# A change to a kernel

A Trainium2 kernel in raw Bass. Each change is traced through the code before it is run; then its result is given, and at the end why.

## The inputs

From the reference program:

~~~python
D_MODEL = 2048
BATCH = 1
SEQ = 256
DEPTH = 1
ATT_HEAD_DIM = 128
ATT_HEADS_PER_GROUP = 8
DILATION_GROUPS = ((128, 1), (512, 4), (2048, 16))
N_ATT_GROUPS = len(DILATION_GROUPS)
ATT_GROUP_WIDTH = ATT_HEADS_PER_GROUP * ATT_HEAD_DIM
ROPE_DIM = ATT_HEAD_DIM // 4
ROPE_THETA = 500000.0
ATT_BLOCK = 128
RET_HEADS = 8
RET_QK_DIM = D_MODEL // 16
RET_V_DIM = 2 * RET_QK_DIM
RET_CHUNK = 128
RET_ROT_BASE = 10000.0
N_EXPERT_GROUPS = 4
EXPERTS_PER_GROUP = 8
N_EXPERTS = N_EXPERT_GROUPS * EXPERTS_PER_GROUP
TOP_K = 2
EXPERT_HIDDEN = D_MODEL // 4
MOE_BLOCK = 128
ALPHA = (2.0 * DEPTH) ** 0.25
BETA = (8.0 * DEPTH) ** -0.25
LN_EPS = 1e-5
NEG_INF = -1e30
IN_SPLITS = (N_ATT_GROUPS * ATT_GROUP_WIDTH,) * 3 + (RET_HEADS * RET_QK_DIM,) * 2 + (RET_HEADS * RET_V_DIM,) * 2 + (D_MODEL,) * 2
IN_WIDTH = sum(IN_SPLITS)
kernel_name = "hybrid_dilated_attn_retention_hmoe_deepnorm"
_drawn_inputs = setup_inputs
def setup_inputs(seed: int = 0) -> dict:
    key = jax.random.key(seed)
    ks = jax.random.split(key, 17)
    f32 = jnp.float32
    L, D = DEPTH, D_MODEL
    nrm = lambda k, shape, scale: jax.random.normal(k, shape, f32) * scale
    return {
        "x": nrm(ks[0], (BATCH, SEQ, D), 1.0),
        "positions": jnp.broadcast_to(jnp.arange(SEQ, dtype=jnp.int32), (BATCH, SEQ)),
        "w_in": nrm(ks[1], (L, D, IN_WIDTH), D ** -0.5),
        "w_branch_attn": nrm(ks[2], (L, ATT_GROUP_WIDTH, D), ATT_GROUP_WIDTH ** -0.5),
        "w_branch_ret": nrm(ks[3], (L, RET_HEADS * RET_V_DIM, D), (RET_HEADS * RET_V_DIM) ** -0.5),
        "w_out": nrm(ks[4], (L, D, D), BETA * D ** -0.5),
        "ln1_scale": 1.0 + nrm(ks[5], (L, D), 0.02),
        "ln1_bias": nrm(ks[6], (L, D), 0.02),
        "w_group_router": nrm(ks[7], (L, D, N_EXPERT_GROUPS), D ** -0.5),
        "b_group_router": nrm(ks[8], (L, N_EXPERT_GROUPS), 0.01),
        "w_expert_router": nrm(ks[9], (L, N_EXPERT_GROUPS, D, EXPERTS_PER_GROUP), D ** -0.5),
        "b_expert_router": nrm(ks[10], (L, N_EXPERT_GROUPS, EXPERTS_PER_GROUP), 0.01),
        "w_expert_gate": nrm(ks[11], (L, N_EXPERTS, D, EXPERT_HIDDEN), D ** -0.5),
        "w_expert_up": nrm(ks[12], (L, N_EXPERTS, D, EXPERT_HIDDEN), D ** -0.5),
        "w_expert_down": nrm(ks[13], (L, N_EXPERTS, EXPERT_HIDDEN, D), BETA * EXPERT_HIDDEN ** -0.5),
        "ln2_scale": 1.0 + nrm(ks[14], (L, D), 0.02),
        "ln2_bias": nrm(ks[15], (L, D), 0.02),
    }
def setup_inputs(seed=0):
    import zlib
    import numpy as np
    out = dict(_drawn_inputs(seed))
    spreads = {}
    factors = {'b_group_router': 18.636, 'b_expert_router': 8.0, 'ln2_scale': 7.768, 'ln2_bias': 7.664}
    for name, (base, spread) in spreads.items():
        noise = np.random.default_rng([zlib.crc32(name.encode()), seed]).standard_normal(out[name].shape)
        drawn = base * np.exp(spread * noise) if base else spread * noise
        out[name] = __import__('jax').numpy.asarray(drawn.astype(out[name].dtype))
    for name, factor in factors.items():
        out[name] = (out[name] * factor).astype(out[name].dtype)
    return out
~~~

## The kernel

This version passes the check below. Parts that the changes do not touch are left out, as marked.

~~~python
import math
from contextlib import ExitStack
import numpy as np
import concourse.bass as bass
from concourse import mybir
F32 = mybir.dt.float32
F32R = mybir.dt.float32r
I32 = mybir.dt.int32
ALU = mybir.AluOpType
ACT = mybir.ActivationFunctionType
AX_X = mybir.AxisListType.X
P = 128
SEQ = 256
TOK = SEQ // P
D = 2048
KD = D // P
CH = 512
# ... lines 18 to 27 left out
NE, NGRP, EPG = 32, 4, 8
HID = 512
KH = HID // P
ROWS = 64
ASSIGN = SEQ * 2
MORE = ASSIGN // ROWS
# ... lines 34 to 89 left out
KQ = 8
UNITS = 6
GU = 4
KB2 = KH // (UNITS - GU)
QS = KD // KQ
WR_LOADS = QS * (1 + NGRP) + 4
# ... lines 96 to 109 left out
C_END = C_MASK + KEYS
# ... lines 111 to 118 left out
def constants():
    t = np.arange(P)
    first = np.zeros((P, C_END), np.float32)
    col = C_MASK
    for tile in range(TOK):
        q = tile * P + t[:, None]
        k = np.arange((tile + 1) * P)[None, :]
        for window, dilation in GROUPS:
            ok = (k <= q) & (q - k <= window) & ((q - k) % dilation == 0)
            first[:, col:col + k.size] = np.where(ok, 0.0, NEG)
            col += k.size
    first[:, C_ID:C_ID + P] = np.eye(P)
    first[:, C_TRI:C_TRI + P] = t[:, None] <= t[None, :]
    inv_a = 500000.0 ** (-np.arange(0, 2 * ROT_A, 2) / (2 * ROT_A))
    inv_r = 10000.0 ** (-np.linspace(0.0, 1.0, ROT_R))
    first[:, C_INV:C_INV + NI] = np.concatenate([inv_a, inv_r])
    gamma = 1.0 - 2.0 ** (-5.0 - np.arange(HEADS))
    n = (np.arange(TOK)[None, :] * P + t[:, None]).astype(np.float64)
    for half in range(2):
        for tile in range(TOK):
            for h in range(HH):
                at = (half * TOK + tile) * HH + h
                g = gamma[half * HH + h]
                first[:, C_QS + at] = g ** n[:, tile]
                first[:, C_KS + at] = g ** -n[:, tile] * DH ** -0.5
# ... lines 144 to 149 left out
    route[:, R_ROW] = t % ROWS
    route[:, R_ID:R_ID + P] = np.eye(P)
    return first, route
def build(nc, x, positions, w_in, w_branch_attn, w_branch_ret, w_out, ln1_scale, ln1_bias,
# ... lines 154 to 157 left out
    def at(name, kb, shape, dtype=F32):
# ... lines 159 to 213 left out
    Z = at("Z", 180, [TOK, D])
    XC = at("XC", 176, [TOK, CH])
    W = at("W", 80, [UNITS, 8 * CH])
# ... lines 217 to 219 left out
    XT = at("XT", 0, [KD, ASSIGN + ROWS])
# ... lines 221 to 269 left out
    ITAB = small("ITAB", [2 * MORE + 1 + NE], I32)
    XE = at("XE", 36, [KD, ROWS])
    TG = at("TG", 40, [HID])
    SG = at("SG", 42, [HID])
    HB = at("HB", 44, [HID])
    HT = at("HT", 46, [KH, ROWS])
    YH = at("YH", 48, [2 * CH], F32R)
    YL = at("YL", 72, [2 * CH], F32R)
# ... lines 278 to 283 left out
    HITW = at("HITW", 70, [2, SEQ])
    GS = at("GS", 76, [SEQ], F32R)
    YPR = at("YPR", 176, [2 * SEQ])
    WTR = at("WTR", 178, [2 * SEQ])
    BS2 = at("BS2", 78, [TOK, 4, 6])
    MV2 = at("MV2", 78.5, [TOK, 2])
# ... lines 290 to 292 left out
    WROW = at("WROW", 78.9, [1])
    PS = ctx.enter_context(nc.psum_tensor("PS", [P, 8, CH], F32))
# ... lines 295 to 297 left out
    def sem(name):
        return ctx.enter_context(nc.semaphore(name))
    raw_landed = [sem(f"raw_landed{i}") for i in range(RING)]
    hi_done, lo_done, tile_used = sem("hi_done"), sem("lo_done"), sem("tile_used")
    sums_read = sem("sums_read")
    x_landed = [sem(f"x_landed{q}") for q in range(4)]
    pos_landed, c_landed, m_landed = sem("pos_landed"), sem("c_landed"), sem("m_landed")
    x_turned, x_high, x_low, red_done, trig_done = (sem("x_turned"), sem("x_high"), sem("x_low"),
                                                    sem("red_done"), sem("trig_done"))
    nat_ready, rotated, g_used = sem("nat_ready"), sem("rotated"), sem("g_used")
    turned, turn_read = sem("turned"), sem("turn_read")
    scored, masked, exped = sem("scored"), sem("masked"), sem("exped")
    p_turned, pt_act, pt_dve, o_done, o_norm = (sem("p_turned"), sem("pt_act"), sem("pt_dve"),
                                                sem("o_done"), sem("o_norm"))
    r_scored, r_masked, r_done, r_stats, r_rstd, r_norm, r_turned, r_read = (
        sem("r_scored"), sem("r_masked"), sem("r_done"), sem("r_stats"), sem("r_rstd"),
        sem("r_norm"), sem("r_turned"), sem("r_read"))
    b_high, b_low, m_ready, m_turned, m_read = (sem("b_high"), sem("b_low"), sem("m_ready"),
                                                sem("m_turned"), sem("m_read"))
    y_read, xc_landed, z_done = sem("y_read"), sem("xc_landed"), sem("z_done")
    m_high, m_low = sem("m_high"), sem("m_low")
    rc_landed, wr_landed, ln_stats, ln_rstd, nmr_ready, zn_dve, zn_act = (
        sem("rc_landed"), sem("wr_landed"), sem("ln_stats"), sem("ln_rstd"), sem("nmr_ready"),
        sem("zn_dve"), sem("zn_act"))
    z_high, z_low, z_turned, x1_act, x1_dve, logits, lt_read, lt_turned = (
        sem("z_high"), sem("z_low"), sem("z_turned"), sem("x1_act"), sem("x1_dve"), sem("logits"),
        sem("lt_read"), sem("lt_turned"))
    placed, counts_read, diag_ready, row_sums, row_read = (sem("placed"), sem("counts_read"),
                                                           sem("diag_ready"), sem("row_sums"),
                                                           sem("row_read"))
    g_max, g_exp, v_diff, v_exp, assigned, counted, val_ready, row_done, table_ready = (
        sem("g_max"), sem("g_exp"), sem("v_diff"), sem("v_exp"), sem("assigned"), sem("counted"),
# ... lines 330 to 337 stand in the diff
    s1_landed, s2_landed, scaled, c_stats, c_rstd, rows_done, stored = (
        sem("s1_landed"), sem("s2_landed"), sem("scaled"), sem("c_stats"), sem("c_rstd"),
        sem("rows_done"), sem("stored"))
    x_rows = x.rearrange("b (t p) d -> p (b t) d", p=P)
    out_rows = out.rearrange("b (t p) d -> p (b t) d", p=P)
    w_in_k = w_in.rearrange("l (k p) n -> p (l k) n", p=P)
    w_a_k = w_branch_attn.rearrange("l (k p) n -> p (l k) n", p=P)
    w_r_k = w_branch_ret.rearrange("l (k p) n -> p (l k) n", p=P)
    w_o_k = w_out.rearrange("l (k p) n -> p (l k) n", p=P)
    gate_w = w_expert_gate.rearrange("l e (j p k) h -> p (l e) j (k h)", p=P, k=KQ)
    up_w = w_expert_up.rearrange("l e (j p k) h -> p (l e) j (k h)", p=P, k=KQ)
    down_w = w_expert_down.rearrange("l e (p u b) d -> p (l e) u (b d)", u=UNITS - GU, b=KB2)
    def channels(row, k):
        return row.rearrange("p (j c k) -> p j k c", j=QS, k=KQ)[:, k // KQ, k % KQ]
    def turn_index(kind, a, t=0):
        return next(n for n, (_, kd, b, u) in enumerate(TURNS) if (kd, b, u) == (kind, a, t))
    def load_tile(eng, tile, i, src):
        eng.wait_ge(lo_done, tile + 1)
        eng.dma_start(RAW[:, i % RING], src).then_inc(raw_landed[i % RING], 16)
    def split_high(act, tile, i, turn):
        act.wait_ge(raw_landed[i % RING], (turn + i // RING) * 16 + 16)
        act.wait_ge(tile_used, tile + 1)
        act.activation(WH[:, i % RING], RAW[:, i % RING], ACT.Copy).then_inc(hi_done, 1)
    def split_low(dve, tile, i):
        dve.wait_ge(hi_done, tile + 1)
        dve.tensor_tensor(WL[:, i % RING], RAW[:, i % RING], WH[:, i % RING].bitcast(F32),
                          ALU.subtract).then_inc(lo_done, 1)
    def multiply_tile(pe, tile, i, high, low, k0, bank, first, last):
        pe.wait_ge(lo_done, tile + RING + 1)
        for j in range(KT):
            for t in range(TOK):
                hs, ls = (s[:, k0 + j, t * P:(t + 1) * P] for s in (high, low))
                wh, wl = WH[:, i % RING, j], WL[:, i % RING, j]
                end = last and j == KT - 1
                pe.matmul(PS[:, bank + t], hs, wh, start=first and j == 0, stop=False)
                pe.matmul(PS[:, bank + t], hs, wl, start=False, stop=False)
                mm = pe.matmul(PS[:, bank + t], ls, wh, start=False, stop=end)
        mm.then_inc(tile_used, 1)
        return mm
    block = ctx.enter_context(nc.Block())
    @block.sync
    def _(sp):
        def load_x(q):
            sp.dma_start(XN[:, :, q * CH:(q + 1) * CH], x_rows[:, :, q * CH:(q + 1) * CH]).then_inc(x_landed[q], 16)
        sp.sem_inc(lo_done, RING)
        sp.dma_start(CST[:, 0:C_FIRST], consts[:, 0:C_FIRST]).then_inc(c_landed, 16)
        for half in range(2):
            for c, (_, _, col, step) in enumerate(CHUNKS):
                for i in range(TPC):
                    load_tile(sp, half * TILES + c * TPC + i, i,
                              w_in_k[:, KT * i:KT * i + KT, half * step + col:half * step + col + CH])
                    if half == 0 and c == 0:
                        if i < 4:
                            load_x(i)
                        if i == 3:
                            sp.dma_start(POSI[:], positions.rearrange("b (t p) -> p (b t)", p=P),
                                         allow_slow_non_contiguous=True).then_inc(pos_landed, 16)
# ... lines 395 to 410 stand in the diff
            load_tile(sp, T2 + n, n, (w_a_k if a else w_r_k)[:, KT * i:KT * i + KT, j * CH:(j + 1) * CH])
            if n in EARLY:
                if EARLY[n] == 0:
                    sp.wait_ge(y_read, 4)
                else:
                    sp.wait_ge(tile_used, T2 + RING)
                load_slot(0, 0, EARLY[n])
        for n in range(OUT):
            j, i = divmod(n, TPC)
            load_tile(sp, T3 + n, n, w_o_k[:, KT * i:KT * i + KT, j * CH:(j + 1) * CH])
            if n == 12:
                sp.wait_ge(m_low, KD)
                sp.dma_start(XC[:], x_rows[:, :, 0:CH]).then_inc(xc_landed, 16)
            if i == TPC - 2 and j:
                sp.wait_ge(z_done, j)
                sp.dma_start(XC[:], x_rows[:, :, j * CH:(j + 1) * CH]).then_inc(xc_landed, 16)
            if n == 11:
                sp.wait_ge(y_read, 8)
                sp.wait_ge(m_turned, 8)
                sp.dma_start(RC[:], route_consts).then_inc(rc_landed, 16)
                for j in range(QS):
                    ks = slice(KQ * j, KQ * j + KQ)
                    sp.dma_start(WR[:, ks, 0:NGRP],
                                 w_group_router.rearrange("l (j p k) g -> p (l j) k g", p=P, k=KQ)[:, j],
                                 allow_slow_non_contiguous=True).then_inc(wr_landed, 16)
                    for g in range(NGRP):
                        sp.dma_start(WR[:, ks, NGRP + EPG * g:NGRP + EPG * g + EPG],
                                     w_expert_router[:, g].rearrange("l (j p k) e -> p (l j) k e", p=P, k=KQ)[:, j],
                                     allow_slow_non_contiguous=True).then_inc(wr_landed, 16)
                for m, v in enumerate((ln1_scale, ln1_bias)):
                    sp.dma_start(LSB[:, m].rearrange("p (j k) -> p j k", k=KQ),
                                 v.rearrange("l (j p k) -> p (l j) k", p=P, k=KQ),
                                 allow_slow_non_contiguous=True).then_inc(wr_landed, 16)
                sp.dma_start(BR_B[:, 0:NGRP], b_group_router.broadcast_to((P, NGRP))).then_inc(wr_landed, 16)
                sp.dma_start(BR_B[:, NGRP:NGRP + NE], b_expert_router.rearrange("l g e -> l (g e)")
                             .broadcast_to((P, NE))).then_inc(wr_landed, 16)
            if n in LATE:
                if n == 10:
                    sp.wait_ge(y_read, 8)
                load_slot(0, 0, LATE[n])
# ... lines 451 to 458 stand in the diff
        sp.wait_ge(table_ready, 1)
        n_more = sp.value_load(ITAB[0:1, 2 * MORE:2 * MORE + 1], min_val=0, max_val=MORE)
        with sp.If(n_more > 0):
# ... lines 462 to 468 stand in the diff
            sp.dma_start(out_rows[:, t, c0:c0 + 2 * CH], Z[:, t, c0:c0 + 2 * CH]).then_inc(stored, 16)
        sp.wait_ge(stored, 16 * 2 * TOK)
# ... lines 471 to 477 stand in the diff
                pe.wait_ge(x_landed[b // 2], 16)
            if b >= X_BANKS:
                pe.wait_ge(x_low, b - X_BANKS + 1)
            for k in (2 * b, 2 * b + 1):
                for t in range(TOK):
                    c0 = (k % 2) * SEQ + t * P
                    mm = pe.transpose(PS[:, 2 + b % X_BANKS, c0:c0 + P], XN[:, t, k * P:(k + 1) * P], ident)
            mm.then_inc(x_turned, 1)
        turn_x(0)
        turn_x(1)
        def chunk_read(half, c):
            if c in NATS:
                pe.wait_ge(nat_ready, half * len(NATS) + NATS.index(c) + 1)
            else:
                pe.wait_ge(sums_read, half * NP + PLAIN.index(c) + 2)
        def att_scores(half, h):
            pe.wait_ge(turn_read, half * NT + turn_index("chunk", 2 * NG - 1, 1) + 2)
            if h:
                pe.wait_ge(o_norm, half * HH + h)
            for t in range(TOK):
                n = (t + 1) * P
                for g in range(NG):
                    dst = PS[:, S0, g * P:g * P + n] if t == 0 else (
                        PS[:, S1:S2 + 1].rearrange("p b n -> p (b n)")[:, g * n:(g + 1) * n])
                    mm = pe.matmul(dst, QT[:, g, h, t * P:(t + 1) * P], KTT[:, g, h, 0:n],
                                   start=True, stop=True)
            mm.then_inc(scored, 1)
        def att_turn(half, h):
# ... lines 506 to 641 left out
        for b in range(8):
            pe.wait_ge(zn_dve, 2 * (b // 4) + 2)
            pe.wait_ge(zn_act, 2 * (b // 4) + 2)
            for k in (2 * b, 2 * b + 1):
                for t in range(TOK):
                    c0 = (k % 2) * SEQ + t * P
                    mm = pe.transpose(PS[:, b, c0:c0 + P], channels(Z[:, t], k), rid)
# ... lines 649 to 658 left out
                               RC[p0:p0 + NR, R_ID + p0:R_ID + p0 + NR], start=True, stop=True)
        mm.then_inc(lt_turned, 1)
        pe.wait_ge(assigned, 1)
        pe.matmul(PS[:, 1, PL:PL + 2 * NE], upper, AC[:].rearrange("p t e -> p (t e)"), start=True, stop=False)
        pe.matmul(PS[:, 1, PL + NE:PL + 2 * NE], ones, AC[:, 0], start=False, stop=False)
        pe.matmul(PS[:, 1, PL:PL + 2 * NE], ones, CUM[:].rearrange("p t e -> p (t e)"), start=False,
                  stop=True).then_inc(placed, 1)
        pe.matmul(PS[:, 7, PST:PST + NE], ones, CUM[:, 0], start=True, stop=True)
        pe.matmul(PS[:, 7, PNS:PNS + NE], ones, AC[:, 0], start=True, stop=False)
        pe.matmul(PS[:, 7, PNS:PNS + NE], ones, AC[:, 1], start=False, stop=True).then_inc(counted, 1)
        def sort_rows(k):
            bank = 2 + k % 6
            if k >= 6:
                pe.wait_ge(xt_stored, k - 5)
            elif bank == 7:
                pe.wait_ge(counts_read, 1)
            for t in range(TOK):
                if k == 0:
                    pe.wait_ge(sel_ready, t + 1)
                    pe.wait_ge(z_low, t + 1)
                for part in (ZH, ZL):
                    mm = pe.matmul(PS[:, bank], channels(part[:, t], k), SEL[:, t],
                                   start=t == 0 and part is ZH, stop=t == 1 and part is ZL)
            mm.then_inc(xt_sums, 1)
        def gate_up(item, q, rows):
            for m in range(2):
                pe.wait_ge(w_landed[2 * q + m], item * 16 + 16)
            for j in range(KQ):
                k = KQ * q + j
# ... lines 688 to 695 stand in the diff
                mm = pe.transpose(PS[:, 1, b * ROWS:(b + 1) * ROWS],
# ... lines 697 to 704 stand in the diff
                    for m in range(2):
                        col = (b % KB2) * D + (2 * m + n) * CH
                        mm = pe.matmul(PS[m * ROWS:(m + 1) * ROWS, 2 + n], HT[:, b],
# ... lines 708 to 727 stand in the diff
                sort_rows(2 * c + 1)
            if c in (4, 8):
                pe.wait_ge(xt_stored, 2 * c)
                gate_up(0, c // 4 - 1, XT)
            if c in (5, 6):
                pe.wait_ge(diag_ready, 1)
                if c == 6:
                    pe.wait_ge(row_read, 1)
                pe.matmul(PS[:, 1], ones, DIAG[:, c - 5].rearrange("p a n -> p (a n)"), start=True,
                          stop=True).then_inc(row_sums, 1)
            if c == 7:
                pe.wait_ge(row_read, 2)
                pe.wait_ge(val_ready, 1)
                pe.matmul(PS[0:1, 1, 0:MORE], VAL[:, 0:1], rid[:, 0:MORE], start=True, stop=True)
# ... lines 742 to 762 stand in the diff
        act.sem_inc(sums_read, 1)
        act.sem_inc(turn_read, 1)
        def high_x(b):
            act.wait_ge(x_turned, b + 1)
            act.activation(XH[:, 2 * b:2 * b + 2].rearrange("p k n -> p (k n)"), PS[:, 2 + b % X_BANKS],
                           ACT.Copy).then_inc(x_high, 1)
        def read_chunk(half, c):
            kind, g, _, _ = CHUNKS[c]
            act.wait_ge(tile_used, half * TILES + TPC * (c + 1) + RING)
            src = PS[:, pair(half, c):pair(half, c) + 2]
            if c in NATS:
                before = [d for d in NATS if d < c]
                if before and before[-1] in ROTS:
                    act.wait_ge(turned, half * NT + turn_index("chunk", before[-1], 1) + 1)
                elif before:
                    act.wait_ge(g_used, half * len(GRS) + GRS.index(before[-1]) + 1)
                if kind == "gr":
                    act.activation(TH[:], src, ACT.Tanh, scale=0.5)
                act.activation(NAT[:], src, ACT.Copy).then_inc(nat_ready, 1)
            elif kind == "va":
                act.activation(VA[:, g], src, ACT.Copy).then_inc(sums_read, 1)
            elif kind == "vr":
                act.activation(VR[:, g], src, ACT.Copy).then_inc(sums_read, 1)
            else:
                dst = GT[:, half:half + 1, g // 2, :, (g % 2) * CH:(g % 2 + 1) * CH]
                act.activation(dst.rearrange("p o t n -> p (o t) n"), src, ACT.Tanh,
                               scale=0.5).then_inc(sums_read, 1)
        def read_turn(half, n, kind, a, t):
# ... lines 791 to 875 left out
            if n in M_PAIRS:
                merged_high(M_PAIRS[n])
        act.wait_ge(nmr_ready, 1)
        for j in range(4):
            cols = slice(j * CH, (j + 1) * CH)
            act.activation(Z[:, 1, cols], Z[:, 1, cols], ACT.Identity, bias=NMR[:, 1:2],
                           scale=RSTD1[:, 1:2]).then_inc(zn_act, 1)
        act.wait_ge(wr_landed, 16 * WR_LOADS)
        for b in range(0, 8, 2):
            act.wait_ge(z_turned, b + 1)
            for k in (2 * b, 2 * b + 1):
                mm = act.activation(X1T[:, k], PS[:, b, (k % 2) * SEQ:(k % 2 + 1) * SEQ], ACT.Identity,
                                    bias=LSB[:, 1, k:k + 1], scale=LSB[:, 0, k:k + 1])
            mm.then_inc(x1_act, 1)
        act.wait_ge(zn_dve, 4)
        act.wait_ge(zn_act, 4)
        for t in range(TOK):
            act.activation(ZH[:, t], Z[:, t], ACT.Copy).then_inc(z_high, 1)
        act.wait_ge(logits, 1)
        for p0 in (0, 64):
            act.activation(LTS[p0:p0 + NGRP + NE], PS[p0:p0 + NGRP + NE, 0, 0:SEQ], ACT.Copy).then_inc(lt_read, 1)
        act.wait_ge(g_max, 1)
        act.activation(G4[:], G4[:], ACT.Exp).then_inc(g_exp, 1)
        act.wait_ge(v_diff, 1)
        act.activation(V2[:], V2[:], ACT.Exp).then_inc(v_exp, 1)
        for k in range(KD):
            act.wait_ge(xt_sums, k + 1)
            if k == 6:
# ... lines 904 to 927 stand in the diff
            if part == 0:
                dve.wait_ge(c_landed, 16)
                dve.wait_ge(pos_landed, 16)
                dve.tensor_copy(POSF[:], POSI[:])
                dve.memset(HALFN[:], -0.5)
                dve.drain()
                for t in range(TOK):
                    dve.tensor_scalar(ANG[:, t], CST[:, C_INV:C_INV + NI], POSF[:, t:t + 1], None, ALU.mult)
                dve.drain()
                for f, quarter in ((0, 0.25), (1, 0.0)):
                    dve.tensor_scalar(TURN[:, f], ANG[:], 1.0 / (2 * math.pi), quarter, ALU.mult, ALU.add)
            c1 = 6.28125
            c2 = float(np.float32(math.floor((2 * math.pi - c1) * 2 ** 21) / 2 ** 21))
            c3 = 2 * math.pi - c1 - c2
            if part == 1:
                whole = 1.5 * 2.0 ** 23
                dve.tensor_scalar(TURN[:], TURN[:], whole, whole, ALU.add, ALU.subtract)
                dve.drain()
                for f in range(2):
                    dve.scalar_tensor_tensor(RED[:, f], TURN[:, f], -c1, ANG[:], ALU.mult, ALU.add)
                dve.drain()
                dve.scalar_tensor_tensor(RED[:], TURN[:], -c2, RED[:], ALU.mult, ALU.add)
            if part == 2:
                dve.scalar_tensor_tensor(RED[:], TURN[:], -c3, RED[:], ALU.mult, ALU.add)
                dve.drain()
                dve.tensor_scalar(RED[:, 0], RED[:, 0], math.pi / 2, None, ALU.add)
                dve.drain()
                dve.tensor_scalar(RED[:], RED[:], 3.1415925, -3.1415925, ALU.min, ALU.max).then_inc(red_done, 1)
# ... lines 956 to 1026 left out
        def ret_norm(half, h):
            dve.wait_ge(r_done, half * HH + h + 1)
            for t in range(TOK):
                dve.bn_stats(BST[:, t], PS[:, S1, t * RV:(t + 1) * RV])
            dve.drain()
            for t in range(TOK):
                last = dve.bn_aggr(MV[:, t], BST[:, t])
# ... lines 1034 to 1104 left out
        def residual(j):
# ... lines 1106 to 1109 left out
            dve.scalar_tensor_tensor(Z[:, :, j * CH:(j + 1) * CH], XC[:], ALPHA,
                                     PS[:, out_pair(j):out_pair(j) + 2], ALU.mult, ALU.add).then_inc(z_done, 1)
            dve.drain()
            for t in range(TOK):
                dve.bn_stats(BS1[:, t, j], Z[:, t, j * CH:(j + 1) * CH])
# ... lines 1115 to 1130 left out
        for t in range(TOK):
            last = dve.bn_aggr(MV1[:, t], BS1[:, t].rearrange("p j s -> p (j s)"))
# ... lines 1133 to 1135 left out
        for j in range(4):
            cols = slice(j * CH, (j + 1) * CH)
            dve.tensor_scalar(Z[:, 0, cols], Z[:, 0, cols], MV1[:, 0, 0:1], RSTD1[:, 0:1], ALU.subtract,
# ... lines 1139 to 1147 left out
        def low_half(t):
            dve.wait_ge(z_high, t + 1)
            dve.tensor_tensor(ZL[:, t], Z[:, t], ZH[:, t].bitcast(F32), ALU.subtract).then_inc(z_low, 1)
# ... lines 1151 to 1156 left out
        def first_max(vals, n, top, index, tmp):
            dve.tensor_reduce(top, vals, AX_X, ALU.max)
# ... lines 1159 to 1163 left out
            dve.tensor_reduce(index, tmp, AX_X, ALU.min)
# ... lines 1165 to 1199 left out
        def pick(dst, src):
# ... lines 1201 to 1203 left out
            dve.tensor_reduce(dst[:].rearrange("p n t -> p (n t)"),
                              PICK[:].rearrange("p n t e -> p (n t) e"), AX_X, ALU.add)
# ... lines 1206 to 1218 left out
        for t in range(TOK):
            dve.scalar_tensor_tensor(Z[:, t], Z[:, t], ALPHA, S1B[:], ALU.mult, ALU.mult)
        dve.drain()
        for t in range(TOK):
            last = dve.scalar_tensor_tensor(Z[:, t], B1B[:], ALPHA, Z[:, t], ALU.mult, ALU.add)
# ... lines 1224 to 1226 left out
        dve.tensor_reduce(GSUM[:], G4[:], AX_X, ALU.add)
# ... lines 1228 to 1252 left out
        dve.tensor_scalar(NOV[:], NS[:], float(ROWS), None, ALU.is_gt)
        dve.drain()
        for b in range(2, SEQ // ROWS):
            dve.scalar_tensor_tensor(NOV[:], NS[:], float(b * ROWS), NOV[:], ALU.is_gt, ALU.add)
# ... lines 1257 to 1259 left out
        dve.tensor_scalar(BLK[:], RANK[:], float(ROWS), None, ALU.is_ge)
# ... lines 1261 to 1268 left out
        dve.scalar_tensor_tensor(BLK[:], BLK[:], float(ROWS), RANK[:], ALU.mult, ALU.add)
# ... lines 1270 to 1273 left out
            for n in range(2):
                for t in range(TOK):
                    last = dve.tensor_scalar(DIAG[:, f, TOK * n + t], ident, v[:, n, t:t + 1], None, ALU.mult)
        last.then_inc(diag_ready, 1)
        pidx = RC[:, R_P:R_P + 1]
        dve.tensor_scalar(PA[:], OVS[:], pidx, None, ALU.is_le)
        dve.tensor_scalar(PB[:], OVE[:], pidx, None, ALU.is_gt)
        dve.drain()
        dve.tensor_tensor(PA[:], PA[:], PB[:], ALU.mult)
        dve.drain()
        dve.tensor_tensor(PB[:], PA[:], RC[:, R_E:R_E + NE], ALU.mult)
        dve.drain()
        dve.tensor_reduce(VAL[:, 0:1], PB[:], AX_X, ALU.add)
        dve.drain()
        dve.tensor_scalar(PB[:], OVS[:], pidx, -1.0, ALU.subtract, ALU.add)
        dve.drain()
        dve.scalar_tensor_tensor(PB[:], PB[:], -float(ROWS), START[:], ALU.mult, ALU.add)
        dve.drain()
        dve.tensor_tensor(PB[:], PB[:], PA[:], ALU.mult)
        dve.drain()
        dve.tensor_reduce(VAL[:, 1:2], PB[:], AX_X, ALU.add)
        dve.tensor_reduce(VAL[:, 2:3], NOV[:], AX_X, ALU.add).then_inc(val_ready, 1)
        dve.memset(XT[:, :, ASSIGN:ASSIGN + ROWS], 0.0).then_inc(pad_done, 1)
        for f, rows in enumerate((YPR, WTR)):
            dve.wait_ge(row_sums, f + 1)
            dve.tensor_copy(rows[:], PS[:, 1]).then_inc(row_read, 1)
        dve.wait_ge(row_done, 1)
        dve.tensor_copy(ITAB[0:1, 0:2 * MORE + 1], PS[0:1, 1, 0:2 * MORE + 1])
# ... lines 1302 to 1315 stand in the diff
            dve.tensor_scalar(HIT[:].rearrange("p n t -> p (n t)"), YPR[:], PBASE[:, 0:1], None, ALU.is_equal)
            dve.drain()
# ... lines 1318 to 1353 stand in the diff
                cols = slice(h * 2 * CH, (h + 1) * 2 * CH)
                dve.scalar_tensor_tensor(Z[:, t, cols], Z[:, t, cols], MV2[:, t, 0:1], S2B[:, cols],
                                         ALU.subtract, ALU.mult)
            dve.drain()
            if t == 0:
                dve.wait_ge(c_rstd, 2)
            for h in range(2):
                cols = slice(h * 2 * CH, (h + 1) * 2 * CH)
                dve.scalar_tensor_tensor(Z[:, t, cols], Z[:, t, cols], RSTD2[:, t:t + 1], B2B[:, cols],
                                         ALU.mult, ALU.add).then_inc(rows_done, 1)
    @block.gpsimd
    def _(pool):
        pool.memset(EPS[:], LN_EPS)
        pool.drain()
        def rstd(var, tmp, dst, half_neg, wait, value, done):
            pool.wait_ge(wait, value)
            pool.tensor_tensor(tmp, var, EPS[:, 0:tmp.shape[1]], ALU.add)
            pool.drain()
            pool.tensor_tensor(dst, tmp, half_neg, ALU.pow).then_inc(done, 1)
        for half in range(2):
            for h in range(HH):
                rstd(MV[:, :, 1], VE[:], RSTD[:], HALFN[:], r_stats, half * HH + h + 1, r_rstd)
        rstd(MV1[:, :, 1], VE1[:], RSTD1[:], NHF[:], ln_stats, 1, ln_rstd)
        def take(item, row):
            pool.tensor_copy(XE[:], XT[:, :, bass.ds(row, ROWS)]).then_inc(xe_ready, 1)
        pool.wait_ge(table_ready, 1)
        pool.wait_ge(pad_done, 1)
        pool.wait_ge(xt_stored, KD)
# ... lines 1382 to 1396 stand in the diff
_INS = ["x", "positions", "w_in", "w_branch_attn", "w_branch_ret", "w_out", "ln1_scale", "ln1_bias",
        "w_group_router", "b_group_router", "w_expert_router", "b_expert_router", "w_expert_gate",
        "w_expert_up", "w_expert_down", "ln2_scale", "ln2_bias"]
def kernel(**inputs):
    import numpy as _np
    import concourse.bacc as _bacc
    from concourse import mybir as _mybir
    from concourse.bass_utils import run_bass_kernel_spmd as _run
    nc = _bacc.Bacc("TRN2", target_bir_lowering=False, num_devices=1)
    arrays, args = {}, []
    first, route = constants()
    both = [(n, _np.ascontiguousarray(inputs[n])) for n in _INS] + [("first", first), ("route", route)]
    for name, a in both:
        arrays[f"in_{name}_dram"] = a
        args.append(nc.dram_tensor(f"in_{name}_dram", a.shape, _mybir.dt.from_np(a.dtype), kind="ExternalInput").ap())
    args.append(nc.dram_tensor("out_dram", (1, SEQ, D), _mybir.dt.float32, kind="ExternalOutput").ap())
    build(nc, *args)
    r = _run(nc, [arrays], core_ids=[0])
    return r.results[0]["out_dram"]
~~~

## The check

Each version is built for the chip and then run in the instruction-level simulator with its race detector on. The run must end, and the outputs must be finite and agree with the reference within bounds. A version can fail by a data race, a semaphore race, a deadlock, NaN or inf, wrong values, a read of memory that it has not written, or a refusal by the build. The simulator fills memory that was never written with NaN and refuses most reads of bytes that still belong to an earlier tile.

## Change 1, to the kernel above

~~~diff
--- before.py
+++ after.py
@@ -330,8 +330,9 @@
         sem("val_ready"), sem("row_done"), sem("table_ready"))
     sel_ready, xt_sums, xt_stored, pad_done = sem("sel_ready"), sem("xt_sums"), sem("xt_stored"), sem("pad_done")
     w_landed = [sem(f"w_landed{c}") for c in range(UNITS)]
-    w_used, xe_ready, tanh_done, h_ready, h_turned, ht_ready = (
-        sem("w_used"), sem("xe_ready"), sem("tanh_done"), sem("h_ready"),
+    gu_used, d_used, w_ready = sem("gu_used"), sem("d_used"), sem("w_ready")
+    xe_ready, tanh_done, h_ready, h_turned, ht_ready = (
+        sem("xe_ready"), sem("tanh_done"), sem("h_ready"),
         sem("h_turned"), sem("ht_ready"))
     y_act, y_dve, g_ready, spread, added = (sem("y_act"), sem("y_dve"), sem("g_ready"),
                                             sem("spread"), sem("added"))
@@ -395,16 +396,20 @@
                         if i == 5:
                             sp.dma_start(CST[:, C_FIRST:C_END], consts[:, C_FIRST:C_END]).then_inc(m_landed, 16)
         def load_slot(item, expert, c):
-            sp.wait_ge(w_used, item * UNITS + c + 1)
             if c < GU:
+                sp.wait_ge(gu_used, item * GU + c + 1)
                 src = (gate_w, up_w)[c % 2]
                 sp.dma_start(W[:, c], src[:, bass.ds(expert, 1), c // 2, :]
                              .rearrange("p e n -> p (e n)")).then_inc(w_landed[c], 16)
             else:
+                sp.wait_ge(d_used, item * (UNITS - GU) + c - GU + 1)
                 sp.dma_start(W[:, c], down_w[:, bass.ds(expert, 1), c - GU, :]
                              .rearrange("p e d -> p (e d)")).then_inc(w_landed[c], 16)
-        def load_expert(item, expert):
-            for c in range(UNITS):
+        def load_gate_up(item, expert):
+            for c in range(GU):
+                load_slot(item, expert, c)
+        def load_down(item, expert):
+            for c in range(GU, UNITS):
                 load_slot(item, expert, c)
         for n in range(BR):
             j, a, i = branch_tile(n)
@@ -451,8 +456,11 @@
         sp.wait_ge(tile_used, T4 + RING)
         sp.dma_start(S1B[:], ln1_scale.broadcast_to((P, D))).then_inc(s1_landed, 16)
         sp.dma_start(B1B[:], ln1_bias.broadcast_to((P, D))).then_inc(s1_landed, 16)
-        with sp.Fori(1, NE) as e:
-            load_expert(e, e)
+        load_gate_up(1, 1)
+        with sp.Fori(0, NE - 2) as i:
+            load_gate_up(i + 2, i + 2)
+            load_down(i + 1, i + 1)
+        load_down(NE - 1, NE - 1)
         sp.wait_ge(xt_sums, KD)
         sp.dma_start(S2B[:], ln2_scale.broadcast_to((P, D))).then_inc(s2_landed, 16)
         sp.dma_start(B2B[:], ln2_bias.broadcast_to((P, D))).then_inc(s2_landed, 16)
@@ -462,7 +470,8 @@
             with sp.Fori(0, MORE) as i:
                 with sp.If(i < n_more):
                     expert = sp.value_load(ITAB[0:1, bass.ds(i, 1)], min_val=0, max_val=NE - 1)
-                    load_expert(i + NE, expert)
+                    load_gate_up(i + NE, expert)
+                    load_down(i + NE, expert)
         for n in range(2 * TOK):
             sp.wait_ge(rows_done, n + 1)
             t, c0 = n // 2, (n % 2) * 2 * CH
@@ -471,7 +480,8 @@
     @block.tensor
     def _(pe):
         ident = CST[:, C_ID:C_ID + P]
-        pe.sem_inc(w_used, UNITS)
+        pe.sem_inc(gu_used, GU)
+        pe.sem_inc(d_used, UNITS - GU)
         pe.wait_ge(c_landed, 16)
         def turn_x(b):
             if b % 2 == 0:
@@ -688,8 +698,8 @@
                 for m in range(2):
                     mm = pe.matmul(PS[m * ROWS:(m + 1) * ROWS, 0], rows[:, k, 0:ROWS],
                                    W[:, 2 * q + m, j * HID:(j + 1) * HID], start=k == 0, stop=k == KD - 1)
-            mm.then_inc(w_used, 2)
-        def after_gate_up(item):
+            mm.then_inc(gu_used, 2)
+        def turn_hidden(item):
             pe.wait_ge(table_ready, 1)
             pe.wait_ge(h_ready, item + 1)
             for b in range(KH):
@@ -697,8 +707,10 @@
                                   HB[0:ROWS].rearrange("p (c b) -> p b c", b=KH)[:, b],
                                   RC[0:ROWS, R_ID:R_ID + ROWS])
             mm.then_inc(h_turned, 1)
-            pe.wait_ge(ht_ready, item + 1)
-            for b in range(KH):
+        def down(item, blocks):
+            for b in blocks:
+                if b == 0:
+                    pe.wait_ge(ht_ready, item + 1)
                 if b % KB2 == 0:
                     pe.wait_ge(w_landed[GU + b // KB2], item * 16 + 16)
                 for n in range(2):
@@ -708,20 +720,20 @@
                                        W[:, GU + b // KB2, col:col + CH], start=b == 0,
                                        stop=b == KH - 1)
                 if b % KB2 == KB2 - 1:
-                    mm.then_inc(w_used, 1)
-        def spread_rows(item):
-            pe.wait_ge(g_ready, item + 1)
-            for t in range(TOK):
-                for n in range(2):
-                    pe.wait_ge(added, item * 4 + (2 * t + n + 1))
-                    for part, y, ready in ((0, YH, y_act), (1, YL, y_dve)):
-                        if t == 0:
-                            pe.wait_ge(ready, item * 2 + (n + 1))
-                        for m in range(2):
-                            mm = pe.matmul(PS[:, 4 + 2 * n + m], GS[m * ROWS:(m + 1) * ROWS, t * P:(t + 1) * P],
-                                           y[m * ROWS:(m + 1) * ROWS, n * CH:(n + 1) * CH],
-                                           start=part == 0, stop=part == 1)
-                    mm.then_inc(spread, 1)
+                    mm.then_inc(d_used, 1)
+        def spread_rows(item, t):
+            if t == 0:
+                pe.wait_ge(g_ready, item + 1)
+            for n in range(2):
+                pe.wait_ge(added, item * 4 + (2 * t + n + 1))
+                for part, y, ready in ((0, YH, y_act), (1, YL, y_dve)):
+                    if t == 0:
+                        pe.wait_ge(ready, item * 2 + (n + 1))
+                    for m in range(2):
+                        mm = pe.matmul(PS[:, 4 + 2 * n + m], GS[m * ROWS:(m + 1) * ROWS, t * P:(t + 1) * P],
+                                       y[m * ROWS:(m + 1) * ROWS, n * CH:(n + 1) * CH],
+                                       start=part == 0, stop=part == 1)
+                mm.then_inc(spread, 1)
         for c in range(9):
             if c < 8:
                 sort_rows(2 * c)
@@ -742,21 +754,38 @@
                 pe.matmul(PS[0:1, 1, MORE:2 * MORE], VAL[:, 1:2], rid[:, 0:MORE], start=True, stop=True)
                 pe.matmul(PS[0:1, 1, 2 * MORE:2 * MORE + 1], VAL[:, 2:3], rid[:, 0:1], start=True,
                           stop=True).then_inc(row_done, 1)
-        after_gate_up(0)
-        def expert(item):
-            pe.wait_ge(xe_ready, item + 1)
-            for q in range(QS):
-                gate_up(item, q, XE)
-            spread_rows(item - 1)
-            after_gate_up(item)
-        with pe.Fori(1, NE) as e:
-            expert(e)
+        turn_hidden(0)
+        pe.wait_ge(xe_ready, 2)
+        gate_up(1, 0, XE)
+        gate_up(1, 1, XE)
+        down(0, range(KH))
+        with pe.Fori(0, NE - 2) as i:
+            turn_hidden(i + 1)
+            pe.wait_ge(xe_ready, i + 3)
+            gate_up(i + 2, 0, XE)
+            spread_rows(i, 0)
+            gate_up(i + 2, 1, XE)
+            spread_rows(i, 1)
+            down(i + 1, range(KH))
+        turn_hidden(NE - 1)
+        down(NE - 1, (0, 1))
+        spread_rows(NE - 2, 0)
+        down(NE - 1, (2,))
+        spread_rows(NE - 2, 1)
+        down(NE - 1, (3,))
+        for t in range(TOK):
+            spread_rows(NE - 1, t)
         n_more = pe.value_load(ITAB[0:1, 2 * MORE:2 * MORE + 1], min_val=0, max_val=MORE)
         with pe.If(n_more > 0):
             with pe.Fori(0, MORE) as i:
                 with pe.If(i < n_more):
-                    expert(i + NE)
-        spread_rows(n_more + (NE - 1))
+                    pe.wait_ge(xe_ready, i + (NE + 1))
+                    for q in range(QS):
+                        gate_up(i + NE, q, XE)
+                    turn_hidden(i + NE)
+                    down(i + NE, range(KH))
+                    for t in range(TOK):
+                        spread_rows(i + NE, t)
     @block.scalar
     def _(act):
         act.sem_inc(tile_used, RING)
@@ -904,24 +933,33 @@
                 act.wait_ge(scaled, 1)
             act.activation(XT[:, k, 0:ASSIGN], PS[:, 2 + k % 6], ACT.Identity, bias=LSB[:, 1, k:k + 1],
                            scale=LSB[:, 0, k:k + 1]).then_inc(xt_stored, 1)
-        def expert(item):
-            act.wait_ge(w_used, item * UNITS + UNITS + GU)
+        def hidden_tanh(item):
+            act.wait_ge(gu_used, item * GU + 2 * GU)
             act.activation(TG[0:ROWS], PS[0:ROWS, 0], ACT.Tanh, scale=0.5).then_inc(tanh_done, 1)
+        def hidden_copy(item):
             act.wait_ge(h_turned, item + 1)
             act.activation(HT[:].rearrange("p b n -> p (b n)"), PS[:, 1, 0:KH * ROWS],
                            ACT.Copy).then_inc(ht_ready, 1)
-            act.wait_ge(w_used, item * UNITS + 2 * UNITS)
-            act.wait_ge(g_ready, item + 1)
+        def y_high(item):
+            act.wait_ge(d_used, (item + 2) * (UNITS - GU))
+            act.wait_ge(w_ready, item + 1)
             for n in range(2):
                 act.activation(YH[:, n * CH:(n + 1) * CH], PS[:, 2 + n], ACT.Copy,
                                scale=WROW[:, 0:1]).then_inc(y_act, 1)
-        with act.Fori(0, NE) as e:
-            expert(e)
+        hidden_tanh(0)
+        with act.Fori(0, NE - 1) as i:
+            hidden_copy(i)
+            hidden_tanh(i + 1)
+            y_high(i)
+        hidden_copy(NE - 1)
+        y_high(NE - 1)
         n_more = act.value_load(ITAB[0:1, 2 * MORE:2 * MORE + 1], min_val=0, max_val=MORE)
         with act.If(n_more > 0):
             with act.Fori(0, MORE) as i:
                 with act.If(i < n_more):
-                    expert(i + NE)
+                    hidden_tanh(i + NE)
+                    hidden_copy(i + NE)
+                    y_high(i + NE)
     @block.vector
     def _(dve):
         def angles(part):
@@ -1302,14 +1340,14 @@
         dve.tensor_copy(ITAB[0:1, 2 * MORE + 1:2 * MORE + 1 + NE], START[0:1]).then_inc(table_ready, 1)
         dve.wait_ge(xt_sums, KD)
         dve.tensor_scalar(PBASE[:], RC[:, R_ROW:R_ROW + 1], float(-ROWS), None, ALU.add)
-        def expert(item, first=False):
+        def hidden(item):
+            dve.wait_ge(gu_used, item * GU + 2 * GU)
+            dve.scalar_tensor_tensor(SG[0:ROWS], PS[0:ROWS, 0], 0.5, PS[ROWS:2 * ROWS, 0], ALU.mult, ALU.mult)
+            dve.drain()
             dve.wait_ge(tanh_done, item + 1)
-            dve.scalar_tensor_tensor(SG[0:ROWS], TG[0:ROWS], 1.0, PS[0:ROWS, 0], ALU.add, ALU.mult)
-            dve.drain()
-            dve.scalar_tensor_tensor(HB[0:ROWS], SG[0:ROWS], 0.5, PS[ROWS:2 * ROWS, 0], ALU.mult,
+            dve.scalar_tensor_tensor(HB[0:ROWS], TG[0:ROWS], 1.0, SG[0:ROWS], ALU.add,
                                      ALU.mult).then_inc(h_ready, 1)
-            if not first:
-                add_rows(item - 1)
+        def row_weights(item):
             dve.drain()
             dve.tensor_scalar(PBASE[:], PBASE[:], float(ROWS), None, ALU.add)
             dve.drain()
@@ -1318,36 +1356,60 @@
             dve.tensor_tensor(HITW[:].rearrange("p n t -> p (n t)"), HIT[:].rearrange("p n t -> p (n t)"),
                               WTR[:], ALU.mult)
             dve.drain()
-            dve.tensor_reduce(WROW[:], HITW[:].rearrange("p n t -> p (n t)"), AX_X, ALU.add)
+            dve.tensor_reduce(WROW[:], HITW[:].rearrange("p n t -> p (n t)"), AX_X, ALU.add).then_inc(w_ready, 1)
+        def row_tokens(item):
             dve.drain()
             dve.tensor_tensor(GS[:], HIT[:, 0], HIT[:, 1], ALU.add).then_inc(g_ready, 1)
+        def y_low(item):
             for n in range(2):
                 dve.wait_ge(y_act, item * 2 + (n + 1))
                 dve.scalar_tensor_tensor(YL[:, n * CH:(n + 1) * CH], PS[:, 2 + n], WROW[:, 0:1],
                                          YH[:, n * CH:(n + 1) * CH].bitcast(F32), ALU.mult,
                                          ALU.subtract).then_inc(y_dve, 1)
-        def add_rows(item, tiles=range(TOK)):
-            for t in tiles:
-                for n in range(2):
-                    dve.wait_ge(spread, item * 4 + (2 * t + n + 1))
-                    z = Z[:, t].rearrange("p (m n c) -> p n m c", m=2, n=2)[:, n]
-                    dve.tensor_tensor(z, PS[:, 4 + 2 * n:6 + 2 * n], z, ALU.add).then_inc(added, 1)
+        def add_rows(item, t):
+            for n in range(2):
+                dve.wait_ge(spread, item * 4 + (2 * t + n + 1))
+                z = Z[:, t].rearrange("p (m n c) -> p n m c", m=2, n=2)[:, n]
+                dve.tensor_tensor(z, PS[:, 4 + 2 * n:6 + 2 * n], z, ALU.add).then_inc(added, 1)
+        def row_stats(t):
+            dve.drain()
+            for j in range(4):
+                dve.bn_stats(BS2[:, t, j], Z[:, t, j * CH:(j + 1) * CH])
+            dve.drain()
+            dve.bn_aggr(MV2[:, t], BS2[:, t].rearrange("p j s -> p (j s)")).then_inc(c_stats, 1)
         dve.sem_inc(added, 2)
-        expert(0, first=True)
-        with dve.Fori(1, NE) as e:
-            expert(e)
+        hidden(0)
+        hidden(1)
+        row_weights(0)
+        row_tokens(0)
+        with dve.Fori(0, NE - 2) as i:
+            y_low(i)
+            add_rows(i, 0)
+            hidden(i + 2)
+            row_weights(i + 1)
+            add_rows(i, 1)
+            row_tokens(i + 1)
+        y_low(NE - 2)
+        add_rows(NE - 2, 0)
+        row_weights(NE - 1)
+        add_rows(NE - 2, 1)
+        row_tokens(NE - 1)
+        y_low(NE - 1)
+        for t in range(TOK):
+            add_rows(NE - 1, t)
+            row_stats(t)
         n_more = dve.value_load(ITAB[0:1, 2 * MORE:2 * MORE + 1], min_val=0, max_val=MORE)
         with dve.If(n_more > 0):
             with dve.Fori(0, MORE) as i:
                 with dve.If(i < n_more):
-                    expert(i + NE)
-        for t in range(TOK):
-            add_rows(n_more + (NE - 1), [t])
-            dve.drain()
-            for j in range(4):
-                dve.bn_stats(BS2[:, t, j], Z[:, t, j * CH:(j + 1) * CH])
-            dve.drain()
-            dve.bn_aggr(MV2[:, t], BS2[:, t].rearrange("p j s -> p (j s)")).then_inc(c_stats, 1)
+                    hidden(i + NE)
+                    row_weights(i + NE)
+                    row_tokens(i + NE)
+                    y_low(i + NE)
+                    for t in range(TOK):
+                        add_rows(i + NE, t)
+            for t in range(TOK):
+                row_stats(t)
         dve.wait_ge(s2_landed, 32)
         for t in range(TOK):
             for h in range(2):
@@ -1382,15 +1444,16 @@
         pool.sem_inc(xe_ready, 1)
         with pool.Fori(1, NE) as e:
             row = pool.value_load(ITAB[0:1, bass.ds(e + (2 * MORE + 1), 1)], min_val=0, max_val=ASSIGN)
-            pool.wait_ge(w_used, e * UNITS + GU)
+            pool.wait_ge(gu_used, e * GU + GU)
             take(e, row)
         n_more = pool.value_load(ITAB[0:1, 2 * MORE:2 * MORE + 1], min_val=0, max_val=MORE)
         with pool.If(n_more > 0):
             with pool.Fori(0, MORE) as i:
                 with pool.If(i < n_more):
                     row = pool.value_load(ITAB[0:1, bass.ds(i + MORE, 1)], min_val=0, max_val=ASSIGN)
-                    pool.wait_ge(w_used, i * UNITS + NE * UNITS + GU)
+                    pool.wait_ge(gu_used, i * GU + (NE + 1) * GU)
                     take(i + NE, row)
+            pool.wait_ge(c_stats, 2 * TOK)
         for t in range(TOK):
             rstd(MV2[:, t:t + 1, 1], VE2[:, t:t + 1], RSTD2[:, t:t + 1], NHF[:, t:t + 1], c_stats, t + 1, c_rstd)
     ctx.close()
~~~

### Trace

1. The hunks in order.
   - Semaphores: `w_used` becomes `gu_used` (gate/up slots 0-3) and `d_used` (down slots 4-5); `w_ready` is new.
   - SP: `load_slot` waits on the split counts; the loop loads gate/up of i+2 before down of i+1.
   - PE: the initial increments are split. `after_gate_up` becomes `turn_hidden` (bank 1) and `down` (banks 2, 3). `spread_rows` is taken per token tile (banks 4-7). The expert loop is pipelined, with a hand-written end.
   - ACT: split into `hidden_tanh` (bank 0 to TG), `hidden_copy` (bank 1 to HT) and `y_high` (banks 2, 3 to YH).
   - DVE: `hidden` computes SG from bank 0 before `tanh_done`; `row_weights`, `row_tokens`, `y_low`, `add_rows` and `row_stats` are reordered.
   - Pool: takes wait on `gu_used`; on the overflow path it waits for `c_stats` 4.

2. Do the split counts add up? `gu_used` starts at 4 and each `gate_up` adds 2, so item n finishes at 4n+8. Tanh waits `item * GU + 2 * GU`: 8, 12, and 132 for item 31. A load for item 1, slots 0-3, waits 5, 6, 7, 8; q=0 of item 0 gives 6 and q=1 gives 8. `d_used` starts at 2; `y_high(0)` waits 4, and loads for item 1 wait 3 and 4. Pool's take of e waits 4e+4, the value after item e-1, so XE is free. The overflow form `i * GU + (NE + 1) * GU` equals item*4+4. The counts agree.

3. Can the queues wait in a circle? Before its loop PE has `turn_hidden(0)`, `gate_up(1)`, `down(0)`. DVE runs `hidden(0)`, `hidden(1)`, `row_weights(0)`; ACT runs tanh(0), copy(0), tanh(1), `y_high(0)`. SP's gate/up of item 2 waits 9..12, met by `gate_up(1)`. Down of item 1 waits `d_used` 3, met by `down(0)`. The middle trip i=10 needs gate/up 12 and then down 11, the order SP loads them. The last trip i=29 ends with `down(30)`; SP's tail loads down 31 at counts 63 and 64, and `d_used` is 64 by then. No circle appears.

4. Is bank 0 free for `gate_up(i+2)`? It follows `turn_hidden(i+1)`, whose `pe.wait_ge(h_ready, item + 1)` needs HB written. HB follows SG across `dve.drain()` and also waits `tanh_done`. Both readers have finished, so the overwrite is ordered.

5. What about the two readers of bank 0 themselves? DVE now waits only on `gu_used`, then reads `PS[0:ROWS, 0]` and `PS[ROWS:2 * ROWS, 0]`. ACT wakes on the same count and reads `PS[0:ROWS, 0]`. The old `tanh_done` wait stood before the first DVE read; the new one stands after it. The Trainium skill's PSUM page says ScalarE and VectorE must not access one bank and quadrant together, reads against reads included. Partitions 0-63 of bank 0 are shared, and nothing orders the accesses. This is a bank conflict for every item.

6. Are the operands of SG legal? Both tensor inputs of the new `scalar_tensor_tensor` are in PSUM. The same page allows VectorE one tensor input from PSUM, says the second is read as zeros, and says that no error is reported. On the chip that makes SG, and so HB, zero. The printed lines do not show whether the builder refuses it; silent acceptance is what the page describes. This remains a second route, to a refusal or to wrong values.

7. HB, HT, TG and bank 1 in the steady loop. HB(i+1) is written after `gu_used` from `gate_up(i+1)`, later on PE than the transposes of item i, and matmuls complete in program order. TG(i+1) follows `h_turned` i+1, so HB(i) has been computed. HT(i+1) is written after `y_high(i)`, which waited for `down(i)`. Bank 1 is rewritten by `turn_hidden(i+1)` only after `down(i)` had waited for `ht_ready`. All four are ordered.

8. Banks 2 and 3 in the steady loop: is the DVE read in `y_low(i)` finished before `down(i+1)`? PE runs `spread_rows(i, 0)` first, which for n=0 and n=1 waits both `y_act` and `y_dve`, up to 2i+2. Both low reads are therefore complete. The loop is safe through `down(30)`, guarded by the spread of item 29.

9. Does the tail keep that guard? It is `turn_hidden(NE - 1)`, `down(NE - 1, (0, 1))`, and only then `spread_rows(NE - 2, 0)`. Blocks 0 and 1 of item 31 write banks 2 and 3, with `start=b == 0`. The waits before them, besides `table_ready`, are:
   - `h_ready` 32 comes from `hidden(31)`, run in DVE's trip i=29, ahead of `y_low(30)` in DVE order.
   - `ht_ready` 32 comes from ACT's `hidden_copy(31)`, after `y_high(30)`. That covers the ACT reads but not the DVE ones: `y_low` waits for `y_act`, and ACT waits for no `y_dve`.
   - `w_landed[4]` reaches 512 from a load behind `d_used` 63, met inside `down(30)`.

10. Could another edge save it? `y_dve` 62 is waited by PE only in `spread_rows(NE - 2, 0)`, after these writes. DVE's next `added` or `w_ready` increments are not waited before them either. So `PS[:, 2 + n]` read by `y_low(30)` is unordered with the item-31 matmul writes. The weight load may separate them in time, but SP does not wait on `y_low` either. This is a real race on the main path, regardless of `n_more`.

11. Remaining buffers. YH(31) is written after `d_used` 66, hence after the last `down` block, which follows both spreads of item 30. GS(i+1) follows `add_rows(i, 1)`, whose `spread` waits cover all GS reads. WROW(i+1) follows `y_low(i)`, which waited for both ACT uses. Z's `added` counts start at 2, matching the two pairs of banks. Overflow statistics are repeated and Pool waits for 4, so RSTD2 uses the later MV2. These hold.

12. Weighing. The counts and queues let the run proceed. Bank 0 is read by ACT and DVE without order from item 0, and banks 2 and 3 lose their `y_dve` guard at item 31. The two-PSUM-input instruction could fail earlier only if the builder rejects it, and wrong values would appear only at the final comparison. The forecast is a data race, most likely the bank 0 pair or the `down(31)` write against `y_low(30)`.

Verdict before the run: it fails with a data race (chance of passing: 6 in 100).

### Result

The version was refused by the build.

~~~text
AssertionError: scalar_tensor_tensor: in0 and in1 cannot both be in PSUM; an instruction reads at most one non-scalar input from PSUM (copy one to SBUF first)
  line 1476, in kernel: build(nc, *args)
  line 963, in build: @block.vector
  line 1381, in _: hidden(0)
  line 1345, in hidden: dve.scalar_tensor_tensor(SG[0:ROWS], PS[0:ROWS, 0], 0.5, PS[ROWS:2 * ROWS, 0], ALU.mult, ALU.mult)
~~~

## Trying a fix

Step 6 of the trace found this fault: `hidden(0)` makes the SG `scalar_tensor_tensor` take `PS[0:ROWS, 0]` as in0 and `PS[ROWS:2 * ROWS, 0]` as in1, both PSUM. Restoring one PSUM input per instruction cures it; `tanh_done` first also closes step 5, and step 9's tail needs its spread first.

~~~diff
--- before.py
+++ after.py
@@ -769,6 +769,6 @@
             down(i + 1, range(KH))
         turn_hidden(NE - 1)
+        spread_rows(NE - 2, 0)
         down(NE - 1, (0, 1))
-        spread_rows(NE - 2, 0)
         down(NE - 1, (2,))
         spread_rows(NE - 2, 1)
@@ -1342,9 +1342,8 @@
         dve.tensor_scalar(PBASE[:], RC[:, R_ROW:R_ROW + 1], float(-ROWS), None, ALU.add)
         def hidden(item):
-            dve.wait_ge(gu_used, item * GU + 2 * GU)
-            dve.scalar_tensor_tensor(SG[0:ROWS], PS[0:ROWS, 0], 0.5, PS[ROWS:2 * ROWS, 0], ALU.mult, ALU.mult)
-            dve.drain()
             dve.wait_ge(tanh_done, item + 1)
-            dve.scalar_tensor_tensor(HB[0:ROWS], TG[0:ROWS], 1.0, SG[0:ROWS], ALU.add,
+            dve.scalar_tensor_tensor(SG[0:ROWS], TG[0:ROWS], 1.0, PS[0:ROWS, 0], ALU.add, ALU.mult)
+            dve.drain()
+            dve.scalar_tensor_tensor(HB[0:ROWS], SG[0:ROWS], 0.5, PS[ROWS:2 * ROWS, 0], ALU.mult,
                                      ALU.mult).then_inc(h_ready, 1)
         def row_weights(item):
~~~

Each product now has one SBUF and one PSUM input, and `tanh_done` orders ACT's read of bank 0 before DVE's. In the tail, `spread_rows(NE - 2, 0)` waits `y_dve` 62 before item 31 writes banks 2 and 3; its own inputs come from `down(30)`, so no circle forms. The counts are unchanged. The remaining risk is an overlap or ordering fault in left-out lines, or in the new overflow statistics; it weighs little. Chance of passing: 88 in 100.

The patched version passed the check.

The run confirms that one PSUM input per instruction gets past the build and that the patched version passes; it was not run on a chip. The patch cures the fault. It gives up computing `SG` before `tanh_done`, and it places `spread_rows(NE - 2, 0)` ahead of blocks 0 and 1 of `down`. No run tested that move alone. A wait for `y_dve` 62 before `down(NE - 1, (0, 1))` would order the same accesses.

## Why change 1 failed

The rule that decides the case is in the message: at most one non-scalar input from PSUM per instruction. The Trainium skill's PSUM page gives the same limit for VectorE. Before the change, `TG` plus 1.0 was multiplied by the gate half, and `SG` times 0.5 by the up half, so each instruction had one input in SBUF. The assertion fires while the vector block is emitted, so no later check ran.

On a chip. The build refuses this version, so no program exists and nothing reaches a chip.

The trace in hindsight. Step 6 found the exact instruction and quoted the one-input limit, then left the build open: "The printed lines do not show whether the builder refuses it; silent acceptance is what the page describes." The page's reads-as-zeros result describes the chip, not the builder. Step 12 then ranked a race first, although a fault in the operands can be met when the instruction is emitted, before anything runs. The operands alone showed the violation.

Steps 5, 9 and 10 name ordering gaps that no run of this version tested. The patched version closes both: `tanh_done` now precedes DVE's read of bank 0, and `spread_rows(NE - 2, 0)` waits for `y_dve` 62 before `down(NE - 1, (0, 1))` overwrites what `y_low(30)` reads. Step 2's counts hold.

To carry over. When a change regroups a product so that a VectorE instruction takes new operands, list the memory of each tensor input: two from PSUM break the one-input rule, and such an operand fault can be met at build, ahead of any race.
